# A change to a kernel

A Trainium2 kernel in raw Bass. Each change is traced through the code before it is run; then its result is given, and at the end why.

## The inputs

From the reference program:

~~~python
D_MODEL = 1024
BATCH = 1
SEQ = 512
DEPTH = 1
EPS = 1e-6
CHUNK = 128
SSD_INNER = D_MODEL
SSD_HEADDIM = 64
SSD_HEADS = SSD_INNER // SSD_HEADDIM
SSD_GROUPS = 2
SSD_STATE = 128
SSD_CONV = 4
SSD_CONV_DIM = SSD_INNER + 2 * SSD_GROUPS * SSD_STATE
LRU_WIDTH = D_MODEL
LRU_BLOCKS = 4
LRU_BLOCK = LRU_WIDTH // LRU_BLOCKS
LRU_CONV = 4
LRU_C = 8.0
RET_HEADS = 4
RET_QK_DIM = D_MODEL // (2 * RET_HEADS)
RET_V_DIM = D_MODEL // RET_HEADS
RET_WIDTH = RET_HEADS * RET_V_DIM
ROPE_BASE = 10000.0
FFN_DIM = 3 * D_MODEL
FFN_CONV = 3
N_BRANCHES = 3
IN_SPLITS = (SSD_INNER, SSD_CONV_DIM, SSD_HEADS, LRU_WIDTH, LRU_WIDTH,
             RET_HEADS * RET_QK_DIM, RET_HEADS * RET_QK_DIM, RET_WIDTH, RET_WIDTH,
             N_BRANCHES * D_MODEL)
IN_PROJ_DIM = sum(IN_SPLITS)
DEPTH_2 = 2
N_A_LAYERS = DEPTH_2 // 2
N_B_LAYERS = DEPTH_2 - N_A_LAYERS
D_FF = 2816
FFN_HALF = 0.5
MEM_TOKENS = 256
MEM_HEADS = 4
MEM_HEAD_DIM = 64
MEM_WIDTH = MEM_HEADS * MEM_HEAD_DIM
def setup_inputs(seed=0):
    out = dict(first_inputs(seed))
    for name, value in second_inputs(seed + 1).items():
        if name != "x":
            out[name + "_2"] = value
    return out
def setup_inputs(seed=0):
    import zlib
    import numpy as np
    out = dict(_drawn_inputs(seed))
    spreads = {}
    factors = {'ssd_conv_b': 2.708,
     'ssd_norm': 3.94,
     'lru_b_a': 8.0,
     'lru_b_i': 8.0,
     'norm_ffn': 2.726,
     'ffn_conv_b': 3.8,
     'mem_norm_g_2': 8.0,
     'g_mem_q_2': 8.0,
     'g_mem_k_2': 8.0,
     'g_q_lora_2': 8.0,
     'g_q_nope_2': 8.0,
     'g_q_rope_2': 8.0,
     'kv_norm_g_2': 8.0,
     'g_ckv_2': 8.0,
     'g_k_nope_2': 8.0,
     'g_k_rope_2': 8.0}
    for name, (base, spread) in spreads.items():
        noise = np.random.default_rng([zlib.crc32(name.encode()), seed]).standard_normal(out[name].shape)
        drawn = base * np.exp(spread * noise) if base else spread * noise
        out[name] = __import__('jax').numpy.asarray(drawn.astype(out[name].dtype))
    for name, factor in factors.items():
        out[name] = (out[name] * factor).astype(out[name].dtype)
    return out
~~~

## The kernel

This version passes the check below. Parts that the changes do not touch are left out, as marked.

~~~python
from contextlib import ExitStack
import numpy as np
import concourse.bass as bass
from concourse import mybir
F32 = mybir.dt.float32
F32R = mybir.dt.float32r
I32 = mybir.dt.int32
ALU = mybir.AluOpType
ACT = mybir.ActivationFunctionType
AX = mybir.AxisListType
P = 128
S = 512
D = 1024
DT = D // P
CH = S // P
EPS = 1e-6
KB = 8
RAW, HL = 4, 2
BANKS = 4
AUX = 4
SSD_HEADS, SSD_P, SSD_GROUPS = 16, 64, 2
XBC = 12
LRU_BLOCKS, LRU_C = 4, 8.0
RET_HEADS, RET_DK = 4, 128
F1 = 24
F2 = 22
MEM, MEM_HEADS, MEM_D = 256, 4, 64
MLA_HEADS, QK_DIM = 6, 192
CONV_T = 6
NEG = -1e30
WIDTH = [S - P * c for c in range(CH)]
BANK_CHUNKS = [(5, (0,)), (6, (1, 3)), (7, (2,))]
OFF = [0, WIDTH[0], WIDTH[0] + WIDTH[1] + WIDTH[3], WIDTH[0] + WIDTH[1]]
CAUSAL = sum(WIDTH)
STAGES = [
    ("lru_x", 8, 8, 0), ("gate1", 8, 8, 0), ("lru", 12, 24, 8), ("xbc", 12, 12, 0), ("dt", 1, 1, 0),
    ("br1", 8, 8, 8), ("ssd_y", 0, 8, 8), ("z", 8, 8, 8), ("gate0", 8, 8, 0), ("br0", 8, 8, 8),
# ... lines 38 to 47 stand in the diff
    def __init__(self, n, t, s, panels, tiles, units):
        self.n, self.t, self.s, self.panels, self.tiles, self.units = n, t, s, panels, tiles, units
def schedule():
    out, n, t, s = {}, 0, 0, 0
    for name, panels, tiles, units in STAGES:
# ... lines 53 to 55 left out
ST, PANELS = schedule()
POOL_RUNS = [(1, ST["z"].n), (ST["g"].n + 1, ST["br2"].n), (ST["conv0"].n + 2, ST["wo0"].n),
# ... lines 58 to 75 left out
    out, normed, squared, rotation, last = {}, 0, {True: 0, False: 0}, 0, {}
    for rooted, (name, tiles, dim, cols, by_scalar, slots) in enumerate(SMALL_NORMS):
        n = SmallNorm()
        n.tiles, n.dim, n.cols, n.by_scalar = tiles, dim, cols, by_scalar
        n.slots = [slots[(rotation + j) % len(slots)] for j in range(tiles)]
        n.free = [last.get(x, 0) for x in n.slots]
        n.squared = [squared[by_scalar] + j + 1 for j in range(tiles)]
        rotation, normed, squared[by_scalar] = rotation + tiles, normed + tiles, squared[by_scalar] + tiles
        n.normed, n.rooted = normed, rooted + 1
# ... lines 85 to 88 left out
NORM = small_norms()
# ... lines 90 to 105 left out
    return buf[:, bass.ds(i * step + c, 1)].rearrange("p a n -> p (a n)")
# ... lines 107 to 123 stand in the diff
    def up(self, ins):
        ins.then_inc(self.sem, 1)
# ... lines 126 to 133 left out
def build(nc, A, out):
    with ExitStack() as ctx:
        def sb(stack, name, shape, dt=F32):
            return stack.enter_context(nc.sbuf_tensor(name, shape, dt))
        def sem(name):
            return ctx.enter_context(nc.semaphore(name))
# ... lines 140 to 142 left out
        h_hi = sb(ctx, "h_hi", [P, DT, S], F32R)
        h_lo = sb(ctx, "h_lo", [P, DT, S], F32R)
# ... lines 145 to 149 left out
        rstd = sb(ctx, "rstd", [P, S])
# ... lines 151 to 154 left out
        small = sb(ctx, "small", [P, 164])
# ... lines 156 to 195 left out
        with ExitStack() as two:
            ckv = sb(two, "ckv", [P, 2, S])
            krope = sb(two, "krope", [P, 1, S])
            with ExitStack() as m:
# ... lines 200 to 206 stand in the diff
                    cat_hi = sb(a, "cat_hi", [P, DT, S], F32R)
                    cat_lo = sb(a, "cat_lo", [P, DT, S], F32R)
                    mem_x = sb(a, "mem_x", [P, DT, MEM])
                    mem_hi = sb(a, "mem_hi", [P, DT, MEM], F32R)
                    mem_lo = sb(a, "mem_lo", [P, DT, MEM], F32R)
# ... lines 212 to 214 left out
                with ExitStack() as a:
# ... lines 216 to 218 left out
                    rope2 = sb(a, "rope2", [P, 2, S])
                    q_nope = sb(a, "q_nope", [P, MLA_HEADS, S])
                    k_nope = sb(a, "k_nope", [P, MLA_HEADS, S])
                    v_mla = sb(a, "v_mla", [P, CH, MLA_HEADS * P])
                    with ExitStack() as b:
                        mem_x1 = sb(b, "mem_x1", [P, DT, MEM])
# ... lines 225 to 231 stand in the diff
        mem1_hi, mem1_lo = by_token(h_hi[:, 4:8]), by_token(h_lo[:, 4:8])
        mem_k1, mem_v1 = (spare[:, j].rearrange("p (a n) -> p a n", n=MEM) for j in range(2))
# ... lines 234 to 246 left out
        drained = sem("drained")
        posted = sem("posted")
        conv_done = sem("conv_done")
        dve_step = sem("dve_step")
        acc_ready = sem("acc_ready")
# ... lines 252 to 255 left out
        aux_done = sem("aux_done")
        aux_used = sem("aux_used")
# ... lines 258 to 260 left out
        small_normed = sem("small_normed")
# ... lines 262 to 275 left out
        sin_in = sem("sin_in")
# ... lines 277 to 282 stand in the diff
                    sem(f"{kind}_exp_done"),
                    sem(f"{kind}_prob_ready"),
                    sem(f"{kind}_pt_done"),
                    sem(f"{kind}_pt_copied"),
# ... lines 287 to 305 stand in the diff
        def bank(t):
            return ps[:, t % BANKS]
# ... lines 308 to 395 left out
        def _(pe):
# ... lines 397 to 407 left out
            def bank_free(t, i=None, step=0):
                if t >= BANKS:
                    pe.wait_ge(drained, at(t - BANKS + 1, i, step))
# ... lines 411 to 453 left out
            def aux_tile():
                if aux[0] >= 4:
                    pe.wait_ge(aux_used, aux[0] - 3)
                if norms[0]:
                    pe.wait_ge(rms_done, norms[0])
                aux[0] += 1
                return ps[:, AUX + (aux[0] - 1) % 4]
            def sum_of(name):
                n, dst = NORM[name], aux_tile()
                ones = mat["ones64"] if n.dim == 64 else ONES
                for j in range(n.tiles):
                    pe.wait_ge(act_squared if n.by_scalar else sq_ready, n.squared[j])
                    mm = nc.tensor.matmul(dst[:, 0:n.cols], ones, tmp[:, n.slots[j], 0:n.cols], start=j == 0,
                                          stop=j == n.tiles - 1)
                mm.then_inc(aux_done, 1)
            def memory_sum(value):
# ... lines 470 to 487 stand in the diff
                if last:
# ... lines 489 to 505 stand in the diff
            gemm("gate1", h_hi, h_lo)
            st, conv0 = ST["lru"], 0
# ... lines 508 to 620 left out
            def ffn(name, ready, two=False):
                gemm(name + "_in", h_hi, h_lo, ready, after_first=lambda: late_sum(two))
                gemm(name + "_out", mid_hi, mid_lo, (posted, lambda k: ST[name + "_in"].s + k + 1), F2)
            def half(hd):
                return slice(64 * (hd % 2), 64 * (hd % 2) + 64)
            def memory_turned(drained_to, v_in):
                for j in range(2):
                    pe.wait_ge(drained, drained_to - 1 + j)
                    dst = aux_tile()
                    for c in range(MEM // P):
# ... lines 631 to 639 stand in the diff
                                              a.p_tok[:, hd % 2, c], start=c == 0, stop=c == MEM // P - 1)
                    return mm
                return score, value
            ffn("s0a", new_x("f1_out"), True)
            def conv_part(st, j, ready=None):
                tile_part(st.n + j, st.t + j, h_hi, h_lo, 0, 1, KB, ready=ready)
            for j in range(6):
# ... lines 647 to 656 stand in the diff
            conv_part(ST["conv"], 0)
            sum_of("mk0_0")
            sum_of("mk1_0")
# ... lines 660 to 674 stand in the diff
            gemm("s1a_in0", h_hi, h_lo, new_x("s0b_out"), after_first=late_sum)
# ... lines 676 to 689 left out
            for g in range(3):
# ... lines 691 to 697 left out
                mm.then_inc(panel_done, 1)
                if g == 0:
# ... lines 700 to 716 stand in the diff
                pe.wait_ge(lo_of(n), split_count(n))
                for m in range(min(2, st.tiles - 2 * g)):
                    bank_free(t + m)
# ... lines 720 to 731 stand in the diff
                if j < 3:
                    sum_of(f"k{2 * j}")
                    sum_of(f"k{2 * j + 1}")
# ... lines 735 to 755 stand in the diff
                return nc.tensor.matmul(dst[:, w - P:w], ident_r[:], neg_r[:, 1], start=False, stop=True,
                                        skip_group_check=True)
            def mla_value(dst, hd):
# ... lines 759 to 761 left out
                return mm
# ... lines 763 to 770 stand in the diff
            ffn("s1b", (h_ready, h_tile))
        @block.scalar
        def _(act):
            norms, aux = [0], [0]
            def split(n, i=None, step=0):
                if n >= PANELS:
                    return
                r = n % RAW
                act.wait_ge(w_loaded[r], at(16 * (n // RAW + 1), i, 4 * step))
                if n >= HL:
                    act.wait_ge(panel_done, at(n - HL + 1, i, step))
                nc.scalar.activation(w_hi[:, n % HL], raw[:, r], ACT.Copy).then_inc(hi_ready, 1)
# ... lines 783 to 789 left out
            def gemm(name, dst, func=ACT.Copy, parts=1, groups=None):
                st = ST[name]
                def body(i, o):
                    for b in range(4):
                        for part in range(parts):
                            n = st.n + (4 * o + b) * parts + part
                            split(n + 1, i, 4 * parts)
                        drain(n, st.t + 4 * o + b, dst(4 * o + b, i), i, 4 * parts, 4, func)
                if groups is None:
                    repeat(act, name, 4, body)
                for o in groups or ():
                    body(None, o)
# ... lines 802 to 821 left out
            def root_of(name):
# ... lines 823 to 825 left out
                nc.scalar.activation(tmp[:, n.slots[0], 0:n.cols], ps[:, AUX + (aux[0] - 1) % 4, 0:n.cols], ACT.Sqrt,
                                     bias=eps_col, scale=1.0 / n.dim).then_inc(small_rms, 1)
            def memory_root(r):
                aux[0] += 1
                act.wait_ge(aux_done, aux[0])
# ... lines 831 to 853 stand in the diff
            act.wait_ge(sp_in, 1)
            nc.scalar.activation(small[:, 24:32], small[:, 24:32], ACT.Exp).then_inc(sp_exp, 1)
# ... lines 856 to 964 left out
            def ffn(name, first=root):
                silus(name + "_in", first)
                gemm(name + "_out", to_stage(name + "_out"), parts=3)
            def two_roots():
                root()
                act.wait_ge(ms_ready, 1)
                nc.scalar.activation(spare[:, 1], spare[:, 1], ACT.Sqrt, bias=eps_col, scale=1.0 / D).then_inc(rms_done, 1)
                norms[0] += 1
            ffn("s0a", two_roots)
            for n in range(ST["conv0"].n, ST["mem0"].n):
# ... lines 975 to 981 stand in the diff
                act.wait_ge(drained, st.t)
                for j in range(4):
                    split(st.n + j + 1)
                    drain(st.n + j, st.t + j, k[:, j] if j < 2 else v_in[:, j - 2], cols=MEM)
# ... lines 986 to 993 left out
            for j in range(ST["conv"].panels):
                split(ST["conv"].n + j + 1)
# ... lines 996 to 1005 stand in the diff
# ... lines 1006 to 1017 left out
            for g in range(3):
                split(st.n + g + 1)
                for m in range(4):
                    hd = 2 * g + m // 2
                    drain(st.n + g, st.t + 4 * g + m, (q_nope if m % 2 else k_nope)[:, hd])
                if g == 0:
# ... lines 1024 to 1040 stand in the diff
                if g == 2:
# ... lines 1042 to 1047 left out
            for j in range(2):
# ... lines 1049 to 1055 stand in the diff
            for j in range(len(queries)):
                aux[0] += int(3 <= j < 6)
# ... lines 1058 to 1069 stand in the diff
        def _(dve):
# ... lines 1071 to 1073 left out
            def done(ins):
                steps.up(ins)
                dve.wait_ge(dve_step, steps.value())
            def split(n, i=None, step=0):
                if n >= PANELS or split_by_pool(n):
                    return
                dve.wait_ge(hi_ready, at(n + 1, i, step))
                v.tensor_tensor(w_lo[:, n % HL], raw[:, n % RAW], w_hi[:, n % HL].bitcast(F32), ALU.subtract)\
                    .then_inc(lo_ready, 1)
# ... lines 1083 to 1173 left out
            def aux_tile():
                aux[0] += 1
                dve.wait_ge(aux_done, aux[0])
                return ps[:, AUX + (aux[0] - 1) % 4]
# ... lines 1178 to 1183 left out
            def small_norm(name, tiles, gains):
# ... lines 1185 to 1188 left out
                v.reciprocal(r, r).then_inc(aux_used, 1)
                dve.wait_ge(aux_used, aux[0])
                for tile, gain in zip(tiles, gains):
# ... lines 1192 to 1200 stand in the diff
                dve.wait_ge(a.pv_done, a.t0 + tile + 1)
# ... lines 1202 to 1220 stand in the diff
                    src = stage[:, (st.s + c) % 2]
# ... lines 1222 to 1460 left out
            def ffn(name, gain, first=reciprocal_root, scale=rstd[:], behind=None):
# ... lines 1462 to 1472 stand in the diff
                v.reciprocal(r[:, 0:MEM], r[:, 0:MEM]).then_inc(aux_used, 1)
                dve.wait_ge(aux_used, aux[0])
            def memory_input(l, mem, r, hi, lo, tiles):
                for k in tiles:
                    h = acc[:, MEM * (k % 2):MEM * (k % 2) + MEM]
                    done(v.scalar_tensor_tensor(out=h, in0=mem[:, k], scalar=vcol("mem_norm_g_2", 8 * l + k),
                                                in1=r[:, 0:MEM], op0=ALU.mult, op1=ALU.mult))
                    halves(hi[:, k], lo[:, k], h, h_ready)
# ... lines 1481 to 1487 left out
            ffn("s0a", gain2(0, 1), two_roots, spare[:, 1], norm_x)
# ... lines 1489 to 1495 stand in the diff
                    return
# ... lines 1497 to 1505 left out
            st = ST["conv0"]
# ... lines 1507 to 1541 stand in the diff
            def kv_input(c):
# ... lines 1543 to 1566 left out
            drained_tile(st.t + 2)
# ... lines 1568 to 1574 stand in the diff
            dve.wait_ge(small_normed, NORM["cq"].normed)
            dve.wait_ge(panel_done, st.n + 5)
            for k in range(3):
                halves(cq_hi[:, k], cq_lo[:, k], cq[:, k], lat_ready if k == 2 else None)
# ... lines 1579 to 1584 stand in the diff
            c1 = 6.28125
# ... lines 1586 to 1589 left out
            for k, quarter in ((0, 0.25), (1, 0.0)):
# ... lines 1591 to 1596 left out
                ins = v.tensor_scalar(rope2[:, k], part, -3.1415925, None, ALU.max)
                if k:
# ... lines 1599 to 1626 stand in the diff
                for hd in range(2 * j, 2 * j + 2) if j < 3 else ():
                    small_norm(f"k{hd}", [k_nope[:, hd]], [gk])
            for j in range(2):
                small_norm(f"mk{j}_1", [mem_k1[:, j]], memory_gain("k", 1))
# ... lines 1631 to 1636 stand in the diff
            for j in range(MLA_HEADS):
# ... lines 1638 to 1649 stand in the diff
                times_gain(h_hi[:, k], h_lo[:, k], x[:, k], gain2(1, 2)(k), h_ready)
            ffn("s1b", None)
def panels_of(w, ktiles=KB):
    k, n = w.shape
    parts = -(-ktiles // KB)
    full = np.zeros((parts * KB * P, n), np.float32)
    full[:k] = w
    return full.reshape(parts, KB, P, n // P, P).transpose(3, 0, 2, 1, 4).reshape(-1, P, KB * P)
# ... lines 1658 to 1666 left out
def weight_stream(I):
# ... lines 1668 to 1684 left out
    gb, gc, xt, qm = (panels_of(cw[:, a:b]) for a, b in ((0, n), (n, 2 * n), (2 * n, 3 * n), (3 * n, 3 * n + 256)))
    conv = np.stack([gc, xt, gb], 1).reshape(-1, P, KB * P)
    ukv = I["w_ukv_2"]
    uq = I["w_uq_2"].reshape(-1, MLA_HEADS, QK_DIM)
    uq = np.concatenate([uq[:, :, :P].reshape(-1, MLA_HEADS * P), uq[:, :, P:].reshape(-1, MLA_HEADS * 64)], 1)
    kr = I["w_kr_2"]
    def ffn(l, j):
        w13, w2 = I["ffn_w13_2"][l, j], I["ffn_w2_2"][l, j]
        half2 = F2 * P
        return [interleave(panels_of(w13[:, :half2]), panels_of(w13[:, half2:])), panels_of(w2, F2)]
    s1a_in, s1a_out = ffn(1, 0)
    stream = [panels_of(part["lru_x"]), panels_of(part["gate1"]), *lru, panels_of(part["xbc"]), panels_of(wide(part["dt"])),
# ... lines 1697 to 1703 stand in the diff
    stream += [blocks_of([blk(ukv, k, 4 * g + m) for m in range(4) for k in range(2)]) for g in range(3)]
# ... lines 1705 to 1712 left out
    turn = np.zeros((P, P), f)
    turn[np.arange(1, P, 2), np.arange(0, P, 2)] = -1
    turn[np.arange(0, P, 2), np.arange(1, P, 2)] = 1
    half = np.zeros((P, P), f)
# ... lines 1717 to 1733 left out
    I = {k: np.asarray(a) for k, a in inputs.items()}
# ... lines 1735 to 1738 left out
        I[name] = np.concatenate([I[name].reshape(-1), np.zeros(P - SSD_HEADS, np.float32)])
    for name in ("g_mem_q_2", "g_mem_k_2", "g_q_rope_2", "g_k_rope_2"):
        I[name] = np.repeat(I[name].reshape(-1, 1, 64), 2, 1)
# ... lines 1742 to 1754 left out
~~~

## The check

Each version is built for the chip and then run in the instruction-level simulator with its race detector on. The run must end, and the outputs must be finite and agree with the reference within bounds. A version can fail by a data race, a semaphore race, a deadlock, NaN or inf, wrong values, a read of memory that it has not written, or a refusal by the build. The simulator fills memory that was never written with NaN and refuses most reads of bytes that still belong to an earlier tile.

## Change 1, to the kernel above

~~~diff
--- before.py
+++ after.py
@@ -38,10 +38,10 @@
     ("qk", 8, 8, 0), ("v", 8, 8, 0), ("g", 8, 8, 0), ("ret_y", 8, 16, 8), ("br2", 8, 8, 8),
     ("wo", 8, 8, 8), ("f1_in", 48, 48, 24), ("f1_out", 24, 8, 8),
     ("s0a_in", 44, 44, 22), ("s0a_out", 24, 8, 8),
-    ("conv0", 6, 6, 2), ("qm0", 2, 2, 0), ("mem0", 4, 4, 0), ("conv", 12, 12, 4), ("wo0", 8, 8, 8),
+    ("conv0", 6, 6, 2), ("qm0", 2, 2, 0), ("conv1", 3, 3, 1), ("mem0", 4, 4, 0), ("conv", 9, 9, 3), ("wo0", 8, 8, 8),
     ("s0b_in", 44, 44, 22), ("s0b_out", 24, 8, 8),
     ("s1a_in0", 8, 8, 4), ("ckv", 3, 3, 0), ("s1a_in", 36, 36, 18), ("s1a_out", 24, 8, 8),
-    ("mla_in", 5, 5, 0), ("ukv", 3, 12, 0), ("uq", 5, 9, 0), ("mem1", 4, 4, 0), ("wo1", 8, 8, 8),
+    ("mla_in", 5, 5, 0), ("ukv", 3, 12, 0), ("v_turned", 0, 6, 0), ("uq", 5, 9, 0), ("mem1", 4, 4, 0), ("wo1", 8, 8, 8),
     ("s1b_in", 44, 44, 22), ("s1b_out", 24, 8, 8),
 ]
 class Stage:
@@ -107,17 +107,24 @@
 def col(vec, c, i, step):
     return vec[:, c:c + 1] if i is None else vec[:, bass.ds(i * step + c, 1)]
 class Attention:
-    def __init__(self, sems, heads, u0, t0, width, scale, pairs, probs, p_tok, scores, turned, outs, stat, cat):
+    def __init__(self, sems, heads, chunks, u0, t0, width, scale, pairs, probs, p_tok, scores, turned, outs, lag, stat, cat):
         (self.scored, self.max_ready, self.exp_done, self.prob_ready, self.pt_done, self.pt_copied, self.pv_done,
          self.pv_taken) = sems
-        self.heads, self.n, self.u0, self.t0, self.width, self.scale = heads, heads * CH, u0, t0, width, scale
+        self.heads, self.chunks, self.u0, self.t0, self.width, self.scale = heads, chunks, u0, t0, width, scale
         self.pairs, self.probs, self.p_tok, self.scores, self.turned = pairs, probs, p_tok, scores, turned
-        self.outs, self.stat, self.cat = outs, stat, cat
+        self.outs, self.lag, self.stat, self.cat = outs, lag, stat, cat
+        self.per_head = CH // chunks
+        self.n, self.ahead = heads * self.per_head, len(scores)
     def tile(self, hd):
         return (hd // 2, hd % 2 == 0, hd % 2 == 1) if self.pairs else (hd, True, True)
-    def columns(self, u, which):
-        c = self.stat + 4 * which + u % 4
-        return slice(c, c + 1)
+    def due(self, u, more):
+        at_unit = [self.per_head * (hd + 1) + self.lag + more for hd in range(self.heads)]
+        return [hd for hd, x in enumerate(at_unit) if x == u or u == self.n - 1 < x]
+    def columns(self, u, which, e=None):
+        c = self.stat + 4 * which + u * self.chunks % 4
+        return slice(c, c + self.chunks) if e is None else slice(c + e, c + e + 1)
+    def prob(self, u):
+        return self.probs[:, u % self.probs.shape[1]]
 class Steps:
     def __init__(self, sem):
         self.sem, self.n, self.reg = sem, 0, None
@@ -200,7 +207,7 @@
                 mid_hi = sb(m, "mid_hi", [P, F2, S], F32R)
                 mid_lo = sb(m, "mid_lo", [P, F2, S], F32R)
             with ExitStack() as m:
-                probs = sb(m, "probs", [P, 2, S])
+                probs = sb(m, "probs", [P, 4, S])
                 p_tok = sb(m, "p_tok", [P, 2, CH, S])
                 qm = sb(m, "qm", [P, 2, S])
                 with ExitStack() as a:
@@ -225,7 +232,7 @@
                     with ExitStack() as b:
                         q_rope = sb(b, "q_rope", [P, MLA_HEADS // 2, S])
                 with ExitStack() as a:
-                    mem_probs = sb(a, "mem_probs", [P, 2, MEM])
+                    mem_probs = sb(a, "mem_probs", [P, 2, S])
                     mem_p_tok = sb(a, "mem_p_tok", [P, 2, MEM // P, S])
         ps = ctx.enter_context(nc.psum_tensor("ps", [P, 8, S], F32))
         by_token = lambda ap: ap.rearrange("p a (b n) -> p (a b) n", n=MEM)
@@ -277,6 +284,7 @@
         sin_done = sem("sin_done")
         mem_rms = sem("mem_rms")
         act_squared = sem("act_squared")
+        v_turned = sem("v_turned")
         def attention_sems(kind):
             return [sem(f"{kind}_scored"),
                     sem(f"{kind}_max_ready"),
@@ -287,19 +295,17 @@
                     sem(f"{kind}_pv_done"),
                     sem(f"{kind}_pv_taken")]
         mem_sems = attention_sems("mem")
-        all_keys = lambda lc: MEM
+        all_keys = lambda u: MEM
         mem_att = [
-            Attention(mem_sems, MEM_HEADS, 0, 0, all_keys, MEM_D ** -0.5, True, probs, p_tok, (ps[:, 5], ps[:, 6]),
-                      ps[:, 7], (ps[:, 4],), 80, lambda t: (cat_hi[:, CONV_T + t], cat_lo[:, CONV_T + t])),
-            Attention(mem_sems, MEM_HEADS, MEM_HEADS * CH, MEM_HEADS // 2, all_keys, MEM_D ** -0.5, True, mem_probs,
-                      mem_p_tok, (ps[:, 2], ps[:, 3]), ps[:, 1], (ps[:, 0],), 80,
+            Attention(mem_sems, MEM_HEADS, 2, 0, 0, all_keys, MEM_D ** -0.5, True, probs, p_tok, (ps[:, 5], ps[:, 6]),
+                      (ps[:, 7],), (ps[:, 4],), 1, 80, lambda t: (cat_hi[:, CONV_T + t], cat_lo[:, CONV_T + t])),
+            Attention(mem_sems, MEM_HEADS, 2, MEM_HEADS * CH // 2, MEM_HEADS // 2, all_keys, MEM_D ** -0.5, True, mem_probs,
+                      mem_p_tok, (ps[:, 2], ps[:, 3]), (ps[:, 1],), (ps[:, 0],), 1, 80,
                       lambda t: (h_hi[:, MLA_HEADS + t], h_lo[:, MLA_HEADS + t]))]
-        mla_att = Attention(attention_sems("mla"), MLA_HEADS, 0, 0, lambda lc: P * (lc + 1), QK_DIM ** -0.5, False, probs,
-                            p_tok, (ps[:, 5], ps[:, 6]), ps[:, 7], (ps[:, 4],), 144, lambda t: (h_hi[:, t], h_lo[:, t]))
-        tail_panels = ST["conv"].panels - 3
-        mem_units = [range(mem_att[0].n * j // tail_panels, mem_att[0].n * (j + 1) // tail_panels)
-                     for j in range(tail_panels)]
-        X_UNITS = 8
+        mla_att = Attention(attention_sems("mla"), MLA_HEADS, 1, 0, 0, lambda u: P * (u % CH + 1), QK_DIM ** -0.5, False,
+                            probs, p_tok, (ps[:, 5], ps[:, 6], ps[:, 2], ps[:, 3]), (ps[:, 7], ps[:, 1]),
+                            (ps[:, 4], ps[:, 0]), 2, 144, lambda t: (h_hi[:, t], h_lo[:, t]))
+        TAIL = 7
         IDENT, ONES = mat["ident"], mat["ones"]
         eps_col = small[:, 160:161]
         whole = [(5, 0), (6, 0), (7, 0), (6, WIDTH[1])]
@@ -470,18 +476,18 @@
                 pe.wait_ge(acc_ready, value)
                 nc.tensor.matmul(aux_tile()[:, 0:MEM], ONES, acc[:, 0:MEM], start=True, stop=True).then_inc(aux_done, 1)
             def att_scores(a, score, u):
-                if u >= 2:
-                    pe.wait_ge(a.exp_done, a.u0 + u - 1)
-                score(a.scores[u % 2], u // CH, u % CH).then_inc(a.scored, 1)
+                if u >= a.ahead:
+                    pe.wait_ge(a.exp_done, a.u0 + u - a.ahead + 1)
+                score(a.scores[u % a.ahead], u).then_inc(a.scored, 1)
             def att_start(a, score, tiles):
                 pe.wait_ge(aux_used, aux[0])
                 pe.wait_ge(rms_done, norms[0])
                 pe.wait_ge(drained, tiles)
-                att_scores(a, score, 0)
-                att_scores(a, score, 1)
+                for u in range(a.ahead):
+                    att_scores(a, score, u)
             def att_value(a, value, hd):
                 tile, first, last = a.tile(hd)
-                pe.wait_ge(a.pt_copied, a.u0 + CH * hd + CH)
+                pe.wait_ge(a.pt_copied, a.u0 + a.per_head * (hd + 1))
                 if first and tile >= len(a.outs):
                     pe.wait_ge(a.pv_taken, a.t0 + tile - len(a.outs) + 1)
                 mm = value(a.outs[tile % len(a.outs)], hd)
@@ -489,17 +495,18 @@
                     mm.then_inc(a.pv_done, 1)
             def att_unit(a, score, value, u):
                 pe.wait_ge(a.prob_ready, a.u0 + u + 1)
-                if a.u0 + u:
-                    pe.wait_ge(a.pt_copied, a.u0 + u)
-                for c in range(a.width(u % CH) // P):
-                    mm = nc.tensor.transpose(a.turned[:, P * c:P * c + P], a.probs[:, u % 2, P * c:P * c + P], IDENT)
+                if u >= len(a.turned):
+                    pe.wait_ge(a.pt_copied, a.u0 + u - len(a.turned) + 1)
+                dst, w = a.turned[u % len(a.turned)], a.width(u)
+                for c in range(w // P):
+                    for e in range(a.chunks):
+                        o = P * (a.chunks * c + e)
+                        mm = nc.tensor.transpose(dst[:, o:o + P], a.prob(u)[:, w * e + P * c:w * e + P * c + P], IDENT)
                 mm.then_inc(a.pt_done, 1)
-                if u + 2 < a.n:
-                    att_scores(a, score, u + 2)
-                if u % CH == 1 and u > CH:
-                    att_value(a, value, u // CH - 1)
-                if u == a.n - 1:
-                    att_value(a, value, a.heads - 1)
+                if u + a.ahead < a.n:
+                    att_scores(a, score, u + a.ahead)
+                for hd in a.due(u, 0):
+                    att_value(a, value, hd)
             pe.wait_ge(const_loaded, 32)
             norm_sum(acc_ready, 1)
             gemm("lru_x", h_hi, h_lo, (h_ready, h_tile), groups=(0, 1))
@@ -631,9 +638,12 @@
                         mm = nc.tensor.transpose(dst[:, P * c:P * c + P], v_in[:, j, P * c:P * c + P], IDENT)
                     mm.then_inc(aux_done, 1)
             def memory_attention(a, k, v_tok):
-                def score(dst, hd, lc):
-                    return nc.tensor.matmul(dst[:, 0:MEM], qm[half(hd), hd // 2, P * lc:P * lc + P], k[half(hd), hd // 2],
-                                            start=True, stop=True)
+                def score(dst, u):
+                    hd, q = u // a.per_head, P * a.chunks * (u % a.per_head)
+                    for e in range(a.chunks):
+                        mm = nc.tensor.matmul(dst[:, MEM * e:MEM * e + MEM], qm[half(hd), hd // 2, q + P * e:q + P * e + P],
+                                              k[half(hd), hd // 2], start=True, stop=True)
+                    return mm
                 def value(dst, hd):
                     for c in range(MEM // P):
                         mm = nc.tensor.matmul(dst[half(hd), :], v_tok[:, c, MEM_D * hd:MEM_D * hd + MEM_D],
@@ -647,10 +657,11 @@
                 conv_part(ST["conv0"], j, new_x("s0a_out") if j == 0 else None)
                 if j == 0:
                     late_sum()
-                if j == 3:
-                    memory_sum(6)
             for j in range(2):
                 tile_part(ST["qm0"].n + j, ST["qm0"].t + j, h_hi, h_lo, 0, 1, KB)
+            memory_sum(6)
+            for j in range(3):
+                conv_part(ST["conv1"], j)
             hs[0] += DT
             for j in range(4):
                 tile_part(ST["mem0"].n + j, ST["mem0"].t + j, mem_hi, mem_lo, 0, 1, KB, ready=(h_ready, h_tile), cols=MEM)
@@ -660,15 +671,17 @@
             conv_part(ST["conv"], 1)
             sum_of("mq0_0")
             sum_of("mq1_0")
-            conv_part(ST["conv"], 2)
             memory_turned(ST["mem0"].t + 4, mem_vt)
-            pe.wait_ge(small_normed, NORM["mq1_0"].normed)
             score, value = memory_attention(mem_att[0], mem_k, mem_v)
-            att_start(mem_att[0], score, 0)
-            for j in range(tail_panels):
-                conv_part(ST["conv"], 3 + j)
-                for u in mem_units[j]:
-                    att_unit(mem_att[0], score, value, u)
+            for j in range(TAIL):
+                conv_part(ST["conv"], 2 + j)
+                if j == 0:
+                    pe.wait_ge(small_normed, NORM["mq1_0"].normed)
+                    att_start(mem_att[0], score, 0)
+                else:
+                    att_unit(mem_att[0], score, value, j - 1)
+            for u in range(TAIL - 1, mem_att[0].n):
+                att_unit(mem_att[0], score, value, u)
             gemm("wo0", cat_hi, cat_lo, (posted, lambda k: ST["conv0"].s + min(k, CONV_T - 1) + 1),
                  more=(mem_att[0].pv_taken, lambda k: k - CONV_T + 1 if k >= CONV_T else 0), groups=(0, 1))
             ffn("s0b", new_x("wo0"))
@@ -700,17 +713,16 @@
                     sum_of("cq")
                 if g == 1:
                     memory_sum(7)
-            def values_turned(hd):
+            for hd in range(MLA_HEADS):
+                t = ST["v_turned"].t + hd
+                bank_free(t)
                 pe.wait_ge(drained, ST["ukv"].t + 2 * hd + 2)
-                dst = aux_tile()
                 for c in range(CH):
-                    mm = nc.tensor.transpose(dst[:, P * c:P * c + P], q_nope[:, hd, P * c:P * c + P], IDENT)
-                mm.then_inc(aux_done, 1)
+                    mm = nc.tensor.transpose(bank(t)[:, P * c:P * c + P], q_nope[:, hd, P * c:P * c + P], IDENT)
+                mm.then_inc(v_turned, 1)
             def turn(tile):
                 nc.tensor.matmul(aux_tile(), mat["half_turn"], tile, start=True, stop=True).then_inc(aux_done, 1)
             st = ST["uq"]
-            for hd in range(3):
-                values_turned(hd)
             pe.wait_ge(lat_ready, 2)
             for g in range(5):
                 n, t = st.n + g, st.t + 2 * g
@@ -720,12 +732,6 @@
                     for k in range(3):
                         mm = three(bank(t + m), *blocks(n, 3 * m + k), cq_hi[:, k], cq_lo[:, k], k == 0, k == 2)
                 mm.then_inc(panel_done, 1)
-                if g == 0:
-                    for hd in range(3, MLA_HEADS):
-                        values_turned(hd)
-                if g == 2:
-                    pe.wait_ge(small_normed, NORM["krope"].normed)
-                    turn(krope[:, 0])
             hs[0] += DT
             for j in range(4):
                 tile_part(ST["mem1"].n + j, ST["mem1"].t + j, mem1_hi, mem1_lo, 0, 1, KB, ready=(h_ready, h_tile), cols=MEM)
@@ -735,21 +741,26 @@
             for name in ("mk0_1", "mk1_1", "mq0_1", "mq1_1"):
                 sum_of(name)
             memory_turned(ST["mem1"].t + 4, mem_vt1)
+            pe.wait_ge(small_normed, NORM["krope"].normed)
+            turn(krope[:, 0])
+            score, value = memory_attention(mem_att[1], mem_k1, mem_v1)
+            sum_of("qr0")
             pe.wait_ge(small_normed, NORM["mq1_1"].normed)
-            score, value = memory_attention(mem_att[1], mem_k1, mem_v1)
-            att_start(mem_att[1], score, ST["wo1"].t)
-            for j in range(3):
+            pe.wait_ge(drained, ST["wo1"].t)
+            for u in range(mem_att[1].ahead):
+                att_scores(mem_att[1], score, u)
+            for j in range(1, 3):
                 sum_of(f"qr{j}")
-                att_unit(mem_att[1], score, value, j)
+                att_unit(mem_att[1], score, value, j - 1)
             for j in range(MLA_HEADS):
                 if j < 3:
                     pe.wait_ge(small_normed, NORM[f"qr{j}"].normed)
                     turn(q_rope[:, j])
                 sum_of(f"q{j}")
-                if 3 + j < X_UNITS:
-                    att_unit(mem_att[1], score, value, 3 + j)
+                att_unit(mem_att[1], score, value, j + 2)
             pe.wait_ge(small_normed, NORM["q5"].normed)
-            def mla_score(dst, hd, lc):
+            def mla_score(dst, u):
+                hd, lc = u // CH, u % CH
                 w, q = P * (lc + 1), slice(P * lc, P * lc + P)
                 nc.tensor.matmul(dst[:, 0:w], q_nope[:, hd, q], k_nope[:, hd, 0:w], start=True, stop=False)
                 nc.tensor.matmul(dst[:, 0:w], q_rope[half(hd), hd // 2, q], krope[half(hd), 0, 0:w], start=False, stop=True)
@@ -763,8 +774,6 @@
             att_start(mla_att, mla_score, ST["wo1"].t)
             for u in range(mla_att.n):
                 att_unit(mla_att, mla_score, mla_value, u)
-                if u % 3 == 2:
-                    att_unit(mem_att[1], score, value, X_UNITS + u // 3)
             gemm("wo1", h_hi, h_lo, (mla_att.pv_taken, lambda k: k + 1 if k < MLA_HEADS else MLA_HEADS),
                  more=(mem_att[1].pv_taken, lambda k: mem_att[1].t0 + k - MLA_HEADS + 1 if k >= MLA_HEADS else 0), groups=(0, 1))
             hs[0] += DT
@@ -831,23 +840,26 @@
                 nc.scalar.activation(r[:, 0:MEM], ps[:, AUX + (aux[0] - 1) % 4, 0:MEM], ACT.Sqrt, bias=eps_col,
                                      scale=1.0 / D).then_inc(mem_rms, 1)
             def att_copy(a, u):
-                nb = a.width(u % CH) // P
+                w, hd, q = a.width(u), u // a.per_head, P * a.chunks * (u % a.per_head)
                 act.wait_ge(a.pt_done, a.u0 + u + 1)
-                nc.scalar.activation(a.p_tok[:, u // CH % 2, 0:nb, P * (u % CH):P * (u % CH) + P],
-                                     a.turned[:, 0:P * nb].rearrange("p (c n) -> p c n", n=P), ACT.Copy)\
-                    .then_inc(a.pt_copied, 1)
+                src = a.turned[u % len(a.turned)][:, 0:a.chunks * w]
+                nc.scalar.activation(a.p_tok[:, hd % 2, 0:w // P, q:q + P * a.chunks],
+                                     src.rearrange("p (c n) -> p c n", n=P * a.chunks), ACT.Copy).then_inc(a.pt_copied, 1)
             def att_unit(a, u):
-                w = a.width(u % CH)
+                w, slots = a.width(u), a.probs.shape[1]
                 act.wait_ge(a.max_ready, a.u0 + u + 1)
-                if a.u0 + u >= 2:
-                    act.wait_ge(a.pt_done, a.u0 + u - 1)
-                nc.scalar.activation(a.probs[:, u % 2, 0:w], a.scores[u % 2][:, 0:w], ACT.Exp,
-                                     bias=small[:, a.columns(u, 0)], scale=a.scale,
-                                     accum_out=small[:, a.columns(u, 1)]).then_inc(a.exp_done, 1)
-                if u:
-                    att_copy(a, u - 1)
+                if u >= slots:
+                    act.wait_ge(a.pt_done, a.u0 + u - slots + 1)
+                for e in range(a.chunks):
+                    ins = nc.scalar.activation(a.prob(u)[:, w * e:w * e + w], a.scores[u % a.ahead][:, w * e:w * e + w],
+                                               ACT.Exp, bias=small[:, a.columns(u, 0, e)], scale=a.scale,
+                                               accum_out=small[:, a.columns(u, 1, e)])
+                ins.then_inc(a.exp_done, 1)
+                if u >= a.lag:
+                    att_copy(a, u - a.lag)
                 if u == a.n - 1:
-                    att_copy(a, u)
+                    for late in range(a.n - a.lag, a.n):
+                        att_copy(a, late)
             split(0)
             act.wait_ge(consts_ready, 1)
             nc.scalar.activation(small[0:16, 8:9], vcol("ssd_a_log", 0)[0:16], ACT.Exp).then_inc(sp_exp, 1)
@@ -975,7 +987,7 @@
                 split(n + 1)
                 if n == ST["conv0"].n:
                     root()
-                if n == ST["conv0"].n + 4:
+                if n == ST["conv1"].n:
                     memory_root(spare[:, 0])
             def memory(l, k, v_in):
                 st = ST[f"mem{l}"]
@@ -996,10 +1008,12 @@
                 if j < 2:
                     root_of(f"m{'kq'[j]}0_0")
                     root_of(f"m{'kq'[j]}1_0")
-                if j == 2:
+                if j == 1:
                     aux[0] += 2
-                for u in mem_units[j - 3] if j >= 3 else ():
-                    att_unit(mem_att[0], u)
+                if j >= 2:
+                    att_unit(mem_att[0], j - 2)
+            for u in range(TAIL, mem_att[0].n):
+                att_unit(mem_att[0], u)
             gemm("wo0", to_stage("wo0"))
             ffn("s0b")
             silus("s1a_in0", root)
@@ -1024,17 +1038,18 @@
                     root_of("cq")
                 if g == 1:
                     memory_root(rstd)
-            act.wait_ge(sin_in, 1)
-            nc.scalar.activation(rope2[:, 0:2], rope2[:, 0:2], ACT.Sin).then_inc(sin_done, 1)
             st = ST["uq"]
-            values = aux[0]
-            aux[0] += MLA_HEADS + 1
+            split(st.n + 1)
+            for hd in range(MLA_HEADS):
+                act.wait_ge(v_turned, hd + 1)
+                nc.scalar.activation(v_mla[:, :, P * hd:P * hd + P],
+                                     bank(ST["v_turned"].t + hd).rearrange("p (c n) -> p c n", n=P), ACT.Copy)\
+                    .then_inc(drained, 1)
             for g in range(5):
-                split(st.n + g + 1)
+                if g:
+                    split(st.n + g + 1)
                 for m in range(min(2, st.tiles - 2 * g)):
                     k = 2 * g + m
-                    if k < MLA_HEADS:
-                        act.wait_ge(aux_done, values + k + 1)
                     if k == MLA_HEADS:
                         act.wait_ge(h_ready, 5 * DT)
                     drain(st.n + g, st.t + k, q_nope[:, k] if k < MLA_HEADS else q_rope[:, k - MLA_HEADS])
@@ -1049,7 +1064,9 @@
                 square(f"mq{j}_1", qm[:, j])
             for name in ("mk0_1", "mk1_1", "mq0_1", "mq1_1"):
                 root_of(name)
-            aux[0] += 2
+            act.wait_ge(sin_in, 1)
+            nc.scalar.activation(rope2[:, 0:2], rope2[:, 0:2], ACT.Sin).then_inc(sin_done, 1)
+            aux[0] += 3
             queries = [(f"qr{j}", q_rope[:, j]) for j in range(3)] + [(f"q{hd}", q_nope[:, hd]) for hd in range(MLA_HEADS)]
             square(*queries[0])
             square(*queries[1])
@@ -1058,12 +1075,10 @@
                 root_of(queries[j][0])
                 if j + 2 < len(queries):
                     square(*queries[j + 2])
-                if j < X_UNITS:
+                if j < mem_att[1].n:
                     att_unit(mem_att[1], j)
             for u in range(mla_att.n):
                 att_unit(mla_att, u)
-                if u % 3 == 2:
-                    att_unit(mem_att[1], X_UNITS + u // 3)
             gemm("wo1", to_stage("wo1"))
             ffn("s1b")
         @block.vector
@@ -1192,9 +1207,10 @@
                     v.scalar_tensor_tensor(out=tile, in0=tile, scalar=gain, in1=r, op0=ALU.mult, op1=ALU.mult)\
                         .then_inc(small_normed, 1)
             def att_max(a, u):
-                w = a.width(u % CH)
+                w = a.width(u)
                 dve.wait_ge(a.scored, a.u0 + u + 1)
-                done(v.tensor_reduce(small[:, a.columns(u, 3)], a.scores[u % 2][:, 0:w], AX.X, ALU.max))
+                done(v.tensor_reduce(small[:, a.columns(u, 3)], a.scores[u % a.ahead][:, 0:a.chunks * w].rearrange(
+                    "p (e n) -> p e n", n=w), AX.X, ALU.max))
                 v.tensor_scalar(small[:, a.columns(u, 0)], small[:, a.columns(u, 3)], -a.scale, None, ALU.mult)\
                     .then_inc(a.max_ready, 1)
             def att_out(a, tile):
@@ -1202,19 +1218,20 @@
                 hi, lo = a.cat(tile)
                 halves(hi, lo, a.outs[tile % len(a.outs)], a.pv_taken)
             def att_unit(a, u):
-                if u == 0:
-                    att_max(a, 0)
-                if u + 1 < a.n:
-                    att_max(a, u + 1)
-                w = a.width(u % CH)
+                for later in range(a.ahead) if u == 0 else (u + a.ahead - 1,):
+                    if later < a.n:
+                        att_max(a, later)
+                w = a.width(u)
                 dve.wait_ge(a.exp_done, a.u0 + u + 1)
                 done(v.reciprocal(small[:, a.columns(u, 2)], small[:, a.columns(u, 1)]))
-                v.tensor_scalar(a.probs[:, u % 2, 0:w], a.probs[:, u % 2, 0:w], small[:, a.columns(u, 2)], None, ALU.mult)\
-                    .then_inc(a.prob_ready, 1)
-                if u % CH == 2 and u > CH and a.tile(u // CH - 1)[2]:
-                    att_out(a, a.tile(u // CH - 1)[0])
-                if u == a.n - 1:
-                    att_out(a, a.tile(a.heads - 1)[0])
+                for e in range(a.chunks):
+                    prob = a.prob(u)[:, w * e:w * e + w]
+                    ins = v.tensor_scalar(prob, prob, small[:, a.columns(u, 2, e)], None, ALU.mult)
+                ins.then_inc(a.prob_ready, 1)
+                for hd in a.due(u, 1):
+                    tile, _, last = a.tile(hd)
+                    if last:
+                        att_out(a, tile)
             def residual(scale, name, gain, base=None, squares=False):
                 st = ST[name]
                 def post(c, i):
@@ -1462,11 +1479,12 @@
                 swiglu(name + "_in", first, scale, behind)
                 clear_acc()
                 x_gemm(name + "_out", residual(0.5, name + "_out", gain), 3 if gain else 0, parts=3)
-            def memory_squares(loaded, mem):
+            def memory_squares(loaded, mem, summed):
                 clear_acc()
                 dve.wait_ge(side_loaded, loaded)
                 for k in range(DT):
                     square_sum(mem[:, k], acc_ready if k == DT - 1 else None, MEM, stage[:, 0])
+                dve.wait_ge(acc_ready, summed)
             def memory_rms(r):
                 aux[0] += 1
                 dve.wait_ge(mem_rms, 1 if r is not rstd else 2)
@@ -1489,7 +1507,7 @@
             gc, conv = tmp[:, 0], tmp[:, 1]
             def conv_part(st, j, part, head):
                 p = 3 * (j - head) + part
-                if p or st is ST["conv"]:
+                if p or st is not ST["conv0"]:
                     split(st.n + p + 1)
                 if part == 0:
                     scaled(st.n + p, st.t + p, gc)
@@ -1507,35 +1525,39 @@
             reciprocal_root()
             for part in range(3):
                 conv_part(st, 0, part, 0)
-            memory_squares(48, mem_x)
+            memory_squares(48, mem_x, 6)
             for part in range(3):
                 conv_part(st, 1, part, 0)
             r = spare[:, 0]
-            memory_rms(r)
             for j in range(2):
                 split(ST["qm0"].n + j + 1)
-                memory_input(0, mem_x, r, mem_hi, mem_lo, range(4 * j, 4 * j + 4))
                 scaled(ST["qm0"].n + j, ST["qm0"].t + j, qm[:, j])
+            memory_rms(r)
+            memory_input(0, mem_x, r, mem_hi, mem_lo, range(0, 4))
+            conv_part(ST["conv1"], 2, 0, 2)
+            memory_input(0, mem_x, r, mem_hi, mem_lo, range(4, 8))
+            conv_part(ST["conv1"], 2, 1, 2)
+            conv_part(ST["conv1"], 2, 2, 2)
             for j in range(4):
                 split(ST["mem0"].n + j + 1)
             st = ST["conv"]
             drained_tile(ST["mem0"].t + 1)
             for j in range(2):
                 squares(f"mk{j}_0", mem_k[:, j])
-            conv_part(st, 2, 0, 2)
+            conv_part(st, 3, 0, 3)
             for j in range(2):
                 small_norm(f"mk{j}_0", [mem_k[:, j]], memory_gain("k", 0))
             for j in range(2):
                 squares(f"mq{j}_0", qm[:, j])
-            conv_part(st, 2, 1, 2)
+            conv_part(st, 3, 1, 3)
             for j in range(2):
                 small_norm(f"mq{j}_0", [qm[:, j]], memory_gain("q", 0))
-            conv_part(st, 2, 2, 2)
             memory_values(mem_v)
-            for j in range(tail_panels):
-                conv_part(st, 3 + j // 3, j % 3, 2)
-                for u in mem_units[j]:
-                    att_unit(mem_att[0], u)
+            for j in range(TAIL):
+                conv_part(st, 3 + (2 + j) // 3, (2 + j) % 3, 3)
+                att_unit(mem_att[0], j)
+            for u in range(TAIL, mem_att[0].n):
+                att_unit(mem_att[0], u)
             clear_acc()
             x_gemm("wo0", residual(1.0, "wo0", gain2(0, 2)), 3)
             ffn("s0b", gain2(1, 0))
@@ -1568,7 +1590,7 @@
             squares("cq", *(cq[:, k] for k in range(3)))
             scaled(st.n + 3, st.t + 3, qm[:, 0])
             split(st.n + 5)
-            memory_squares(64, mem_x1)
+            memory_squares(64, mem_x1, 7)
             scaled(st.n + 4, st.t + 4, qm[:, 1])
             split(ST["ukv"].n + 1)
             small_norm("cq", [cq[:, k] for k in range(3)], [vcol("g_q_lora_2", k) for k in range(3)])
@@ -1579,6 +1601,16 @@
             split(ST["ukv"].n + 2)
             memory_rms(rstd)
             split(ST["ukv"].n + 3)
+            def turn(tile):
+                turned = aux_tile()
+                done(v.tensor_tensor(turned, turned, rope2[:, 1], ALU.mult))
+                done(v.tensor_tensor(tile, tile, rope2[:, 0], ALU.mult))
+                v.tensor_tensor(tile, tile, turned, ALU.add).then_inc(aux_used, 1)
+            st = ST["uq"]
+            split(st.n + 1)
+            memory_input(1, mem_x1, rstd, mem1_hi, mem1_lo, range(DT))
+            for j in range(1, 5):
+                split(st.n + j + 1)
             dve.wait_ge(side_loaded, 80)
             angle, turns, part = stage[:, 0], stage[:, 1], cpad[:, 0, 4:]
             magic = 1.5 * 2.0 ** 23
@@ -1599,28 +1631,6 @@
                     ins.then_inc(sin_in, 1)
                 else:
                     done(ins)
-            def turn(tile):
-                turned = aux_tile()
-                done(v.tensor_tensor(turned, turned, rope2[:, 1], ALU.mult))
-                done(v.tensor_tensor(tile, tile, rope2[:, 0], ALU.mult))
-                v.tensor_tensor(tile, tile, turned, ALU.add).then_inc(aux_used, 1)
-            def values(hd):
-                src = aux_tile()
-                v.tensor_copy(v_mla[:, :, P * hd:P * hd + P], src.rearrange("p (c n) -> p c n", n=P)).then_inc(aux_used, 1)
-            st = ST["uq"]
-            split(st.n + 1)
-            for hd in range(3):
-                values(hd)
-            split(st.n + 2)
-            for hd in range(3, MLA_HEADS):
-                values(hd)
-            memory_input(1, mem_x1, rstd, mem1_hi, mem1_lo, range(0, 4))
-            split(st.n + 3)
-            memory_input(1, mem_x1, rstd, mem1_hi, mem1_lo, range(4, 8))
-            split(st.n + 4)
-            dve.wait_ge(sin_done, 1)
-            turn(krope[:, 0])
-            split(st.n + 5)
             gk, gq, gr = vcol("g_k_nope_2", 0), vcol("g_q_nope_2", 0), vcol("g_q_rope_2", 0)
             for j in range(4):
                 split(ST["mem1"].n + j + 1)
@@ -1631,6 +1641,8 @@
             for j in range(2):
                 small_norm(f"mq{j}_1", [qm[:, j]], memory_gain("q", 1))
             memory_values(mem_v1)
+            dve.wait_ge(sin_done, 1)
+            turn(krope[:, 0])
             for j in range(3):
                 small_norm(f"qr{j}", [q_rope[:, j]], [gr])
                 att_unit(mem_att[1], j)
@@ -1638,12 +1650,10 @@
                 if j < 3:
                     turn(q_rope[:, j])
                 small_norm(f"q{j}", [q_nope[:, j]], [gq])
-                if 3 + j < X_UNITS:
+                if 3 + j < mem_att[1].n:
                     att_unit(mem_att[1], 3 + j)
             for u in range(mla_att.n):
                 att_unit(mla_att, u)
-                if u % 3 == 2:
-                    att_unit(mem_att[1], X_UNITS + u // 3)
             clear_acc()
             x_gemm("wo1", residual(1.0, "wo1", None, squares=True), 1)
             for k in range(DT):
@@ -1697,7 +1707,7 @@
               br[1], panels_of(part["z"]), panels_of(part["gate0"]), br[0], panels_of(part["qk"]), panels_of(part["v"]),
               panels_of(part["g"]), panels_of(part["gate2"]), br[2], panels_of(I["w_o"][0]),
               interleave(panels_of(f1[:, :half1]), panels_of(f1[:, half1:])), panels_of(I["ffn_w_out"][0], F1),
-              *ffn(0, 0), conv[:6], qm, panels_of(I["w_mem_kv_2"][0]), conv[6:],
+              *ffn(0, 0), conv[:6], qm, conv[6:9], panels_of(I["w_mem_kv_2"][0]), conv[9:],
               panels_of(I["w_out_2"][0]), *ffn(0, 1),
               s1a_in[:8], panels_of(I["w_dkv_2"]), panels_of(np.concatenate([kr, kr], 1)), s1a_in[8:], s1a_out,
               panels_of(I["mla_w_in_2"][0])]
~~~

### Trace

1. Hunks in order.
 - STAGES: adds "conv1" (3 panels, 3 tiles), cuts "conv" to 9, and adds "v_turned" (0 panels, 6 tiles), which shifts later tile numbers and so PSUM banks.
 - `Attention`: units hold `chunks` query chunks; `ahead`, `lag`, `due`, `prob`; stat columns.
 - `probs` becomes [P,4,S]; `mem_probs` becomes [P,2,S].
 - Semaphore `v_turned`; memory attention gets 8 units of two chunks; MLA scores use banks 5,6,2,3, turned banks 7,1, outs banks 4,0.
 - PE: `att_scores`, `att_value`, `att_unit`, memory score, conv order, v transposes into gemm banks, krope turn later, mem_att[1] units all before MLA.
 - ACT: `att_copy`, `att_unit`, drains of v_turned, Sin later, aux counts.
 - DVE: 3-D max, `due`, `memory_squares` wait, conv1, `values` removed.
 - Stream: conv[6:9] goes before the memory kv panels.

2. Panel order. The stream gives conv[:6], qm, conv[6:9], mem kv, conv[9:], which matches conv0 6, qm0 2, conv1 3, mem0 4, conv 9. DVE's `split` calls: qm0 j=1 names conv1.n; conv1 p=0,1,2 name conv1.n+1, +2 and mem0.n; the mem0 loop reaches conv.n. Units 2,1,3 keep `conv0.s + min(k, 5) + 1` contiguous. Closed.

3. Does moving `memory_sum(6)` deadlock? PE issues it after qm0. ACT reaches `memory_root` at n == conv1.n, after a split that needs only qm0 done. DVE drains qm0 before `memory_rms`. DVE overwrites acc in `memory_input` only after mem_rms, hence after the matmul that reads acc. Closed.

4. mem_att[0] trips, n=8, per_head=2, lag=1. PE value: `due(u,0)` gives 3, 5, 7 and 9, so hd0 at u=3, hd1 at u=5, and hd2 and hd3 at u=7. At u=3 it needs pt_copied 2; ACT copied unit 1 during unit 2. p_tok slot 0 is rewritten by the copy of unit 4, which waits pt_done 5, incremented behind value hd0 on PE; the Trainium skill states matmuls complete in program order. DVE: att_out(0) at u=6, att_out(1) at u=7. PE j=1..6 runs units 0..5, then 6 and 7; ACT j=2..8 runs 0..6, then 7; DVE runs 0..6, then 7. Counts agree.

5. Stat columns. Memory uses 80 + 4*which + (0 or 2), MLA 144 + 4*which + u%4, ending at 159, below eps_col 160. For MLA, max of u+3 rewrites the bias column of u-1; score u+3 waited `exp_done >= u`, so exp u-1 is over. ACT's exp u+4 rewrites the sum column of u only after max_ready u+5, which DVE gives in unit u+1, after reciprocal u. Closed.

6. v_turned. PE waits `bank_free(t)` and drained `ukv.t + 2*hd + 2`; v of head hd is tile 2hd+1, so the count is right. For hd=4 it needs v tile 0 drained, and ACT does that before any uq drain. ACT overwrites q_nope only after v_turned 6, so every transpose has read it. v_mla is complete before PE's `drained >= wo1.t`.

7. mem_att[1] interleave. PE: sum of query i, then unit i-1; ACT: root j, square j+2, unit j; DVE: norm j, unit j. At the last trip PE sums q5, then runs unit 7; ACT squared q5 at j=6, and q5's aux slot needs the turn of qr2 used, done at DVE j=2. ACT's final copy of unit 7 waits for PE unit 7, which needs DVE's prob_ready 16, given before DVE blocks in att_out. ACT aux +3 covers two value turns and the krope turn, in PE's order. No cycle.

8. Dropped `aux_used` wait at mem_att[1]'s start: is mem_v1 ready for value hd0 at u=3? `sum_of("qr2")` needs the aux tile four earlier used, which is the second value turn. Closed.

9. Entry to MLA: banks 2 and 3 are read by exp before prob_ready 16; bank 1 is copied before value hd3's wait `pt_copied >= 16`; bank 0 (MLA tile 1) is written at u=10, behind prob_ready counts that DVE posts after mem att_out(1). No conflict there.

10. Exit from MLA: does wo1 write a bank still being read? `bank(t)` is `ps[:, t % BANKS]`, BANKS 4. Tiles before wo1 that are not multiples of four: dt 1, ckv 3, mla_in 5, uq 9, now v_turned 6; conv0+qm0+conv1+mem0+conv is 24. Before the change 18, so wo1.t % 4 = 2; now 24, so wo1.t % 4 = 0. The first wo1 tile goes to bank 0.

11. Who holds bank 0 then? outs are `(ps[:, 4], ps[:, 0])`, so MLA tiles 1, 3 and 5 lie in bank 0. `due(23,0)` includes hd5 (26 > 23), so PE's last attention act is value hd5 into bank 0, incrementing pv_done to 6. DVE's `due(23,1)` is hd4 (23) and hd5 (27), so at unit 23 it takes tile 4, then waits `pv_done` 6 and reads bank 0 with `halves`.

12. What holds PE back? `gemm("wo1", ..., (mla_att.pv_taken, lambda k: k + 1 ...))`: k=0 needs pv_taken 1, true long before. Value hd5 itself needed only pv_taken 4. `bank_free` needs drained wo1.t-3, already met by the wait for wo1.t. The first weights were split during mem1. So the k=0 matmul into bank 0 directly follows value hd5; pv_taken 6 is asked only at k=5. DVE's read of tile 5 has no order against that write. Previously the first tile was in bank 2, and its k=5 and k=7 waits preceded any write to bank 0.

13. The body of `gemm` is left out; the printed lines pass per-k thresholds. The Trainium skill says a TensorE write against a VectorE read in one bank and quadrant is a collision, with no arbitration.

14. Space: `probs` grows 4096 bytes and the total cannot be formed. `mem_probs` plus `mem_p_tok` is 12288 bytes; the three hidden allocations beneath are not printed, so no verdict rests on them.

15. Forecast: the attention counts hold, and no deadlock appears. The fault expected is wo1's first matmul in bank 0 against DVE's read of MLA tile 5, unordered on every schedule; wrong values could follow, but the race detector should meet the access first.

Verdict before the run: it fails with a data race (chance of passing: 12 in 100).

### Result

The version failed with a data race.

~~~text
PsumBankConflict: PSUM bank conflict (core 0): DVE READ(ps) and the earlier PE WRITE(ps) both use PSUM bank 0, partitions 0-31, and nothing orders them: the earlier instruction is PE instruction #11304 and engine DVE is only synchronized with PE instructions through #11301.
Prior Instruction I-8269 :  PE Matmult out=[dt.float32@ps_set:[[4096, 128], [1, 512]]] in=[dt.float32r@h_hi_set:[[4096, 128], [1, 512]], dt.float32r@w_lo_set+1024:[[2048, 128], [1, 128]]] start_tensor_calc=False stop_tensor_calc=False tile_size=(128, 128) tile_position=(0, 0) 
Current Instruction I-16004 : DVE TensorCopy wait:S[mla_pv_done]>=6 out=[dt.float32r@h_hi_set+2560:[[4096, 128], [1, 512]]] in=[dt.float32@ps_set:[[4096, 128], [1, 512]]]  update:S[dve_step]++1
~~~

## Trying a fix

Steps 10 to 13 found this fault. PE #11304, writing `ps_set` with panel k-tile 0, is wo1's first tile in bank 0; the DVE TensorCopy behind `mla_pv_done` 6 reads MLA tile 5 there. DVE's knowledge ends at #11301. PE must wait for `pv_taken` 6 before wo1.

~~~diff
--- before.py
+++ after.py
@@ -775,4 +775,5 @@
             for u in range(mla_att.n):
                 att_unit(mla_att, mla_score, mla_value, u)
+            pe.wait_ge(mla_att.pv_taken, MLA_HEADS)
             gemm("wo1", h_hi, h_lo, (mla_att.pv_taken, lambda k: k + 1 if k < MLA_HEADS else MLA_HEADS),
                  more=(mem_att[1].pv_taken, lambda k: mem_att[1].t0 + k - MLA_HEADS + 1 if k >= MLA_HEADS else 0), groups=(0, 1))
~~~

The sixth `pv_taken` follows DVE's read of tile 5, so every wo1 write comes after the reads of banks 4 and 0. DVE needs only `pv_done` 6, which PE has already issued, so no cycle arises. No tile, count or allocation changes. The risk left is a second fault after unit 23 that the race hid, such as wo1's shifted banks meeting a left-out line, or wrong values. Chance of passing: 88 in 100.

The patched version passed the check.

The pass confirms that the added wait orders DVE's read of tile 5 before wo1's first write, and that no second fault stood behind it in the simulator; the patched version was not run on a chip. The patch cures the fault and keeps the change's banks. It gives up the overlap of wo1's matmuls at k=0 to 4 with DVE's last take, and the MLA thresholds in `gemm("wo1", ...)` no longer hold anything back.

## Why change 1 failed

The deciding rule is the message's: two engines in one PSUM bank and the same partitions need an order between them. A threshold by k protects the operand in `h_hi`; it does not protect the bank that the first product is written to, unless its value at k=0 covers the last read of that bank, which is needed from the first k on.

Before the change MLA's outs were bank 4 alone, outside wo1's rotation. A chip can be harmed too: by the Trainium skill's PSUM page nothing arbitrates such a collision.

The trace in hindsight. Steps 10 to 12 decided it, and they hold: the sum 24, tile 5 in bank 0, and a threshold of 1 at k=0. The result settles the doubt of step 13: the unprinted body of `gemm` adds no wait that orders the pair. Step 12's account of the earlier order across bank 0 also rests on that body, and it can concern only the memory attention's output there, since MLA's outs were then bank 4 alone. Step 14's "three hidden allocations" is a guess at left-out lines. The trace names no second fault, and the patched version showed none.

To carry over. When a change adds tiles to a stage list whose bank is `t % BANKS`, or gives attention outputs a bank of that rotation, recompute the banks that the next gemm's tiles take, and check for each that a wait ahead of its first write there, at k=0 or earlier, covers the last read of that bank.
